# A change to a kernel

A Trainium2 kernel in raw Bass. Each change is traced through the code before it is run; then its result is given, and at the end why.

## The inputs

From the reference program:

~~~python
D_MODEL = 1024
BATCH = 1
SEQ = 1024
DEPTH = 2
EPS = 1e-5
ATTN_HEADS = 8
ATTN_KV_HEADS = 2
HEAD_DIM = 64
WINDOW = 128
ATTN_BLOCK = 128
ATTN_WIDTH = ATTN_HEADS * HEAD_DIM
KV_WIDTH = ATTN_KV_HEADS * HEAD_DIM
POOL_WINDOWS = (2, 4, 8, 16)
POOL_GROUPS = 4
POOL_WIDTH = D_MODEL // 2
POOL_GROUP_DIM = POOL_WIDTH // POOL_GROUPS
AP_IN = ATTN_WIDTH + 2 * KV_WIDTH + POOL_WIDTH
AP_OUT = ATTN_WIDTH + POOL_WIDTH
SSD_INNER = 2 * D_MODEL
SSD_HEAD_DIM = 64
SSD_HEADS = SSD_INNER // SSD_HEAD_DIM
SSD_GROUPS = 4
SSD_STATE = 128
SSD_CONV = 4
SSD_CHUNK = 128
SSD_CONV_DIM = SSD_INNER + 2 * SSD_GROUPS * SSD_STATE
SSD_IN = 2 * SSD_INNER + 2 * SSD_GROUPS * SSD_STATE + SSD_HEADS
FFN_HIDDEN = -(-8 * D_MODEL // (3 * 256)) * 256
N_EVEN = (DEPTH + 1) // 2
N_ODD = DEPTH // 2
kernel_name = "hybrid_swa_sink_pool_ssd_trunk"
_drawn_inputs = setup_inputs
def setup_inputs(seed: int = 0) -> dict:
    key = jax.random.key(seed)
    ks = jax.random.split(key, 24)
    f32 = jnp.float32
    def nrm(k, shape, scale):
        return jax.random.normal(k, shape, f32) * scale
    x = jax.random.normal(ks[0], (BATCH, SEQ, D_MODEL), f32)
    mix_norm_w = 1.0 + nrm(ks[1], (DEPTH, D_MODEL), 0.1)
    ap_w_in = nrm(ks[2], (N_EVEN, D_MODEL, AP_IN), D_MODEL ** -0.5)
    ap_sinks = nrm(ks[3], (N_EVEN, ATTN_HEADS), 0.5)
    pool_w = nrm(ks[4], (N_EVEN, POOL_GROUPS, POOL_GROUP_DIM, POOL_GROUP_DIM), POOL_GROUP_DIM ** -0.5)
    pool_scale = 1.0 + nrm(ks[5], (N_EVEN, POOL_WIDTH), 0.1)
    ap_w_out = nrm(ks[6], (N_EVEN, AP_OUT, D_MODEL), AP_OUT ** -0.5)
    ssd_w_in = nrm(ks[7], (N_ODD, D_MODEL, SSD_IN), D_MODEL ** -0.5)
    ssd_conv_w = nrm(ks[8], (N_ODD, SSD_CONV, SSD_CONV_DIM), SSD_CONV ** -0.5)
    ssd_conv_b = nrm(ks[9], (N_ODD, SSD_CONV_DIM), 0.02)
    dt0 = jnp.exp(jax.random.uniform(ks[10], (N_ODD, SSD_HEADS), f32, math.log(1e-3), math.log(1e-1)))
    ssd_dt_bias = dt0 + jnp.log(-jnp.expm1(-dt0))
    ssd_A_log = jnp.log(jax.random.uniform(ks[11], (N_ODD, SSD_HEADS), f32, 1.0, 16.0))
    ssd_D = 1.0 + nrm(ks[12], (N_ODD, SSD_HEADS), 0.1)
    ssd_norm_w = 1.0 + nrm(ks[13], (N_ODD, SSD_INNER), 0.1)
    ssd_w_out = nrm(ks[14], (N_ODD, SSD_INNER, D_MODEL), SSD_INNER ** -0.5)
    ffn_norm_w = 1.0 + nrm(ks[15], (DEPTH, D_MODEL), 0.1)
    w_gate = nrm(ks[16], (DEPTH, D_MODEL, FFN_HIDDEN), D_MODEL ** -0.5)
    w_up = nrm(ks[17], (DEPTH, D_MODEL, FFN_HIDDEN), D_MODEL ** -0.5)
    w_down = nrm(ks[18], (DEPTH, FFN_HIDDEN, D_MODEL), FFN_HIDDEN ** -0.5)
    final_norm_w = 1.0 + nrm(ks[19], (D_MODEL,), 0.1)
    return {"x": x, "mix_norm_w": mix_norm_w, "ap_w_in": ap_w_in, "ap_sinks": ap_sinks,
            "pool_w": pool_w, "pool_scale": pool_scale, "ap_w_out": ap_w_out,
            "ssd_w_in": ssd_w_in, "ssd_conv_w": ssd_conv_w, "ssd_conv_b": ssd_conv_b,
            "ssd_dt_bias": ssd_dt_bias, "ssd_A_log": ssd_A_log, "ssd_D": ssd_D,
            "ssd_norm_w": ssd_norm_w, "ssd_w_out": ssd_w_out, "ffn_norm_w": ffn_norm_w,
            "w_gate": w_gate, "w_up": w_up, "w_down": w_down, "final_norm_w": final_norm_w}
def setup_inputs(seed=0):
    import zlib
    import numpy as np
    out = dict(_drawn_inputs(seed))
    spreads = {}
    factors = {'ap_sinks': 8.0, 'ssd_conv_b': 2.99}
    for name, (base, spread) in spreads.items():
        noise = np.random.default_rng([zlib.crc32(name.encode()), seed]).standard_normal(out[name].shape)
        drawn = base * np.exp(spread * noise) if base else spread * noise
        out[name] = __import__('jax').numpy.asarray(drawn.astype(out[name].dtype))
    for name, factor in factors.items():
        out[name] = (out[name] * factor).astype(out[name].dtype)
    return out
~~~

## The kernel

This version passes the check below. Parts that the changes do not touch are left out, as marked.

~~~python
from contextlib import ExitStack
import concourse.bass as bass
from concourse import mybir
F32 = mybir.dt.float32
F32R = mybir.dt.float32r
ALU = mybir.AluOpType
ACT = mybir.ActivationFunctionType
AX_X = mybir.AxisListType.X
P = 128
EPS = 1e-5
NEG = -1e30
WINDOWS = (2, 4, 8, 16)
KV_HEADS, HEADS, HEAD_DIM = 2, 8, 64
PAD = 16
# ... lines 15 to 17 left out
BANK = 512
class Tally:
    def __init__(self, **starts):
        self.n = dict(starts)
        self.i, self.per, self.start = None, {}, {}
    def count(self, name, more=0):
        v = self.n[name] + more
        return v if self.i is None or not self.per.get(name) else self.i * self.per[name] + v
    def add(self, name, k=1):
        self.n[name] += k
    def enter(self, i, **per):
        self.i, self.per, self.start = i, per, dict(self.n)
    def leave(self, trips):
        for name, v in self.n.items():
            per = v - self.start[name]
            assert per == self.per.get(name, 0), (name, per)
            self.n[name] = self.start[name] + per * trips
        self.i = None
def trunk(nc, x, mix_norm_w, ap_w_in, ap_sinks, pool_w, pool_scale, ap_w_out, ssd_w_in, ssd_conv_w,
          ssd_conv_b, ssd_dt_bias, ssd_A_log, ssd_D, ssd_norm_w, ssd_w_out, ffn_norm_w, w_gate, w_up,
          w_down, final_norm_w, out):
    S, DM = x.shape[1], x.shape[2]
    NT = S // P
    NK = DM // P
# ... lines 42 to 45 left out
    FB = 2
    ROUNDS = NF // FB
    INNER = ssd_w_out.shape[1]
    SH = ssd_D.shape[1]
    PH = INNER // SH
    G = 4
    HG = SH // G
    BG = INNER // P // G
    CONV = ssd_conv_w.shape[1]
    CC = ssd_conv_w.shape[2]
    NCB = BG + 2
    assert S == NT * P == 1024 and DM == 1024 and NF == FB * ROUNDS and HG == 8 and BG == 4
    assert CONV == 4 and P == 128 and ap_w_in.shape[2] == AW + 2 * P + 4 * P
    GC_TAP, GC_BIAS = 0, NCB * CONV
    GC_D, GC_NW = GC_BIAS + NCB, GC_BIAS + NCB + BG
    GC_DT = GC_NW + BG
    GC_ACS, GC_DS, GC_CD = GC_DT + NT * HG, GC_DT + 2 * NT * HG, GC_DT + 3 * NT * HG
# ... lines 63 to 70 left out
    with ExitStack() as ctx:
        def sb(name, shape, dt=F32):
            return ctx.enter_context(nc.sbuf_tensor(name, shape, dt))
        def sem(name):
            return ctx.enter_context(nc.semaphore(name))
        xres = sb("xres", [P, NT, DM])
        xn_hi = sb("xn_hi", [P, NK, S], F32R)
        xn_lo = sb("xn_lo", [P, NK, S], F32R)
        raw = [sb(f"w_raw{i}", [P, DM]) for i in range(RAW_SLOTS)]
        w_hi = [sb(f"w_hi{i}", [P, DM], F32R) for i in range(SPLIT_SLOTS)]
        w_lo = [sb(f"w_lo{i}", [P, DM], F32R) for i in range(SPLIT_SLOTS - 1)]
        slot5_at = [nc.sbuf_base - SPLIT_SLOTS * 4 * DM, nc.sbuf_base]
# ... lines 83 to 96 stand in the diff
        ssq, std, rstd = small[:, 76:84], small[:, 84:92], small[:, 92:100]
        row_max, neg_max, row_sum, sink_exp = (
            [small[:, a + 4 * r:a + 4 * r + 4] for r in range(3)] for a in (100, 112, 124, 136))
# ... lines 100 to 107 stand in the diff
            for d in shape:
                n *= d
# ... lines 110 to 116 stand in the diff
        kT = at("kT", 4 * S, [S + P])
        v_ch = at("v_ch", 3 * S, [S])
        vt = at("vt", 4 * S + (S + P), [NT + 1, P])
        UO = 4 * S + 2 * (NT + 1) * P
# ... lines 121 to 126 stand in the diff
        h_lo = at("h_lo", 3072, [FB, S], F32R)
        gate = [at(f"gate{i}", 5120 + i * BANK, [BANK]) for i in range(2)]
# ... lines 129 to 131 left out
        wdt = at("wdt", 10240, [NK, SH])
        wdt_hi = at("wdt_hi", 10496, [NK, SH], F32R)
# ... lines 134 to 142 stand in the diff
        cbm = [at(f"cbm{i}", 4736 + i * P, [P]) for i in range(2)]
        eacs = [at(f"eacs{i}", 4992 + i * BANK, [BG, P]) for i in range(2)]
        state, decayed = at("state", 6016, [HG * PH]), at("decayed", 6528, [HG * PH])
        y_hi = at("y_hi", 0, [BG, S], F32R)
        sq = [[at(f"sq{h}{b}", b * S + BANK if h == 0 else 4 * S + b * BANK, [BANK]) for b in range(BG)]
              for h in range(2)]
        zs = [at(f"zs{b}", b % 2 * BANK, [BANK], origin=slot5_at[b // 2]) for b in range(BG)]
        norm_w3, junk3 = at("norm_w3", 0, [DM], origin=slot5_at[0]), at("junk3", 0, [DM], origin=slot5_at[1])
# ... lines 151 to 163 stand in the diff
        def flat(ap):
            return ap.rearrange("p a b -> p (a b)")
        def f(ap):
            return ap.bitcast(F32)
        NA = 18
        RP, GP = 3 * FB, NCB + 2 * BG
# ... lines 170 to 179 left out
        class Piece:
            def __init__(self, n, i=None, per=0, turns=1):
                self.n, self.i, self.per = n, i, per
                all_ = [n + t * per for t in range(turns)]
                self.slot, self.raw = seq[n]
                assert all(seq[m] == seq[n] for m in all_)
                def back(m, which):
                    return next((d for d in range(1, m + 1) if seq[m - d][which] == seq[m][which]), None)
                def least(which):
                    got = [back(m, which) for m in all_]
                    return None if got[0] is None else min(got)
                self.slot_back, self.raw_back = least(0), least(1)
                def parts(m):
                    return sum(2 if k in halves else 1 for k in range(m + 1) if seq[k][1] == self.raw)
                self.parts = parts(n)
                self.parts_per = parts(n + per) - parts(n) if turns > 1 else 0
            def count(self, more=0):
                return self.n + more if self.i is None else self.i * self.per + (self.n + more)
            def raw_count(self):
                return 16 * self.parts if self.i is None else self.i * (16 * self.parts_per) + 16 * self.parts
# ... lines 200 to 202 left out
        pair_freed = sem("pair_freed")
        out_full = sem("out_full")
        out_added = sem("out_added")
        x_loaded = [sem(f"x_loaded{t}") for t in range(NT)]
        norm_w_loaded, const_loaded, wdt_loaded = sem("norm_w_loaded"), sem("const_loaded"), sem("wdt_loaded")
        masks_ready = sem("masks_ready")
# ... lines 209 to 221 left out
        h_hi_done, h_split = sem("h_hi_done"), sem("h_split")
        wdt_hi_done, wdt_split = sem("wdt_hi_done"), sem("wdt_split")
# ... lines 224 to 230 stand in the diff
        state_ready = sem("state_ready")
        states_full, yoff_full, ydiag_full = sem("states_full"), sem("yoff_full"), sem("ydiag_full")
        yoff_read, y_ready = sem("yoff_read"), sem("y_ready")
# ... lines 234 to 247 left out
        def _(sp):
            def load(piece, *srcs):
                if piece.raw_back is not None:
                    sp.wait_ge(lo_done, piece.count(1 - piece.raw_back))
                dst = raw[piece.raw]
                if len(srcs) == 2 and srcs[0].shape[0] == P:
                    v = dst[:, :].rearrange("p (k c) -> p k c", c=P)
                    for h, s in enumerate(srcs):
                        sp.dma_start(v[:, :, h * HEAD_DIM:(h + 1) * HEAD_DIM], s).then_inc(raw_ready[piece.raw], 16)
                elif len(srcs) == 2:
                    for h, s in enumerate(srcs):
                        sp.dma_start(dst[h * HEAD_DIM:(h + 1) * HEAD_DIM, :], s).then_inc(raw_ready[piece.raw], 16)
                else:
                    s = srcs[0]
                    d = dst[:, :] if len(s.shape) == 2 else dst[:, :].rearrange("p (k c) -> p k c", c=P)
                    sp.dma_start(d, s).then_inc(raw_ready[piece.raw], 16)
            NB = CC // P
            def load_constants():
                for dst, src in ((stage[0:CONV * NB, 0, :], ssd_conv_w[0].rearrange("t (b p) -> (t b) p", p=P)),
# ... lines 267 to 272 left out
                    sp.dma_start(dst, src).then_inc(const_loaded, 16)
# ... lines 274 to 277 left out
            srcs += [(ap_w_out[0, AW + b * P:AW + (b + 1) * P, :],) for b in range(4)]
            srcs += [tuple(ap_w_out[0, h * HEAD_DIM:(h + 1) * HEAD_DIM, :] for h in (i, i + 4)) for i in range(4)]
# ... lines 280 to 285 stand in the diff
                rows = wd.rearrange("(j p) n -> p j n", p=P)
                with sp.Fori(0, ROUNDS) as i:
                    for b in range(FB):
                        for m, w in enumerate((wg, wu)):
# ... lines 290 to 296 left out
            blocks = w_in[:, 0:(dtc // P) * P].rearrange("(k p) (j c) -> p k j c", p=P, c=P)
            rows = ssd_w_out[0].rearrange("(j p) n -> p j n", p=P)
# ... lines 299 to 317 stand in the diff
            pool.memset(eps[:, :], EPS).then_inc(masks_ready, 1)
# ... lines 319 to 325 stand in the diff
                               pattern=[[1, P]], channel_multiplier=-1).then_inc(masks_ready, 1)
            pool.affine_select(out=masks[:, 1, 0:P], in_=masks[:, 1, 0:P], compare_op=ALU.is_ge, fill=NEG, base=-1,
                               pattern=[[1, P]], channel_multiplier=-1).then_inc(masks_ready, 1)
            for m in range(2):
                pool.affine_select(out=masks[:, m, P:2 * P], in_=masks[:, m, P:2 * P], compare_op=ALU.is_ge, fill=NEG,
                                   base=0, pattern=[[-1, P]], channel_multiplier=1).then_inc(masks_ready, 1)
            def lo(piece):
                pool.wait_ge(hi_done, piece.count(1))
                pool.tensor_tensor(w_lo[piece.slot][:, :], raw[piece.raw][:, :], f(w_hi[piece.slot][:, :]),
                                   ALU.subtract).then_inc(lo_done, 1)
# ... lines 336 to 345 left out
            for n in range(10 + LEAD + 2, NA):
                lo(Piece(n))
            def ffn(layer):
                with pool.Fori(0, ROUNDS) as i:
                    for k in range(RP):
# ... lines 351 to 356 stand in the diff
                piece = in_group(g)
                for k in range(NCB + 3):
                    lo(piece(k))
                for c in range(NT):
# ... lines 361 to 364 left out
                    pool.wait_ge(xdt_ready, t.count("chunk", c + 1))
                    if c:
                        pool.wait_ge(states_full, t.count("chunk", c))
                    pool.tensor_tensor(heads(xds), heads(xdt[c % 2]), factor(GC_DS), ALU.mult).then_inc(xds_ready, 1)
                    if c:
                        pool.wait_ge(state_ready, t.count("chunk", c))
# ... lines 371 to 391 left out
            ssd_group(G - 1)
            ffn(1)
        @block.scalar
        def _(act):
# ... lines 396 to 405 stand in the diff
                act.wait_ge(raw_ready[piece.raw], piece.raw_count())
                act.activation(w_hi[piece.slot][:, :], raw[piece.raw][:, :], ACT.Copy).then_inc(hi_done, 1)
            def square(tt, waste=junk):
                act.activation(waste[:, :], xres[:, tt, :], ACT.Square, accum_out=ssq[:, tt:tt + 1]).then_inc(ssq_ready, 1)
# ... lines 410 to 413 left out
            def norm(wait_tile, beside={}, waste=junk, tail=NT - 2):
                unit0 = t.n["unit"]
                def xhi(tt):
                    if tt < tail:
                        act.wait_ge(pair_full, unit0 + tt + 1)
                        src = pair(unit0 + tt)
                    else:
                        act.wait_ge(tail_full, t.count("tail", 1))
                        src = tail_pair(tt)
                        t.add("tail")
                    act.activation(xn_hi[:, :, tt * P:(tt + 1) * P], src.rearrange("p a (b c) -> p (a b) c", c=P), ACT.Copy)\
                        .then_inc(xn_hi_done, 1)
                for tt in range(NT):
                    wait_tile(tt)
                    square(tt, waste)
                    if tt in beside:
                        hi(beside[tt])
                    if tt >= 3:
                        xhi(tt - 3)
# ... lines 433 to 441 stand in the diff
            act.wait_ge(const_ready, 1)
            for b in range(4):
                act.wait_ge(pair_full, t.count("unit", 1))
                act.activation(xn_hi[:, 4 + b, :], flat(pair(t.n["unit"])), ACT.Copy, scale=p_scale[:, b:b + 1])\
# ... lines 446 to 448 left out
            def exps(j):
# ... lines 450 to 454 left out
                act.activation(sink_exp[r], sink_exp[r], ACT.Exp).then_inc(p_ready, 1)
            def v_hi(j):
                rows = slice(64 * (j % 2), 64 * (j % 2) + 64)
                act.wait_ge(v_full, j + 1)
                act.activation(xn_hi[rows, 0:QH, (j // 2) * P:(j // 2 + 1) * P],
                               ps[rows, 6, :].rearrange("p (h q) -> p h q", q=P), ACT.Copy).then_inc(cat_hi_done, 1)
# ... lines 461 to 513 left out
            norm_after_outs({k: Piece(SSD0 + k) for k in range(1, LEAD)})
            act.wait_ge(dts_v, 1)
            act.activation(D[2][:, :, :], D[1][:, :, :], ACT.Exp, scale=-1.0).then_inc(dts_a, 1)
            act.activation(exp_a, exp_a, ACT.Exp).then_inc(dts_a, 1)
# ... lines 518 to 525 stand in the diff
                               d[:, :, :].rearrange("p c s -> p (c s)").rearrange("p (g k) -> p g k", g=G), ACT.Exp)\
                    .then_inc(dts_a, 1)
            t.add("unit")
            def ssd_group(g, last=False):
                piece = in_group(g)
                hi(piece(LEAD))
                act.wait_ge(gc_ready, t.count("group", 1))
                for k in range(NCB):
                    act.wait_ge(pair_full, t.count("unit", 1))
                    act.activation(acc[k % 2][:, :], flat(pair(t.n["unit"])), ACT.Identity,
                                   scale=gc[:, GC_TAP + k * CONV + CONV - 1:GC_TAP + k * CONV + CONV],
                                   bias=gc[:, GC_BIAS + k:GC_BIAS + k + 1]).then_inc(acc_ready, 1)
                    if k < 4:
                        hi(piece(LEAD + 1 + k))
                    act.wait_ge(pair_freed, t.count("unit", 1))
                    dst = (BT[:, :], CT[:, :])[k] if k < 2 else yx[:, k - 2, :]
                    act.activation(dst, acc[k % 2][:, :], ACT.Silu).then_inc(silu_done, 1)
                    t.add("unit")
                    t.add("conv")
                def silu_z(n):
                    act.wait_ge(z_full, t.count("z", n + 1))
# ... lines 547 to 574 stand in the diff
                                   scale=gc[:, GC_NW + b:GC_NW + b + 1]).then_inc(y_hi_done, 1)
                def root(h):
                    act.wait_ge(ssq_full, t.count("ssq", h + 1))
                    act.activation(rms[:, 4 * h:4 * h + 4], ps[:, CB + h, 0:4], ACT.Sqrt, scale=1.0 / (BG * P),
                                   bias=eps[:, :]).then_inc(rms_rooted, 1)
                act.wait_ge(ydiag_full, t.count("chunk"))
# ... lines 581 to 598 left out
                if last:
                    norm_after_outs({NT - 1: piece(GP + 1)}, junk3)
                    for k in range(2, LEAD):
                        hi(piece(GP + k))
                else:
                    t.add("out", 2 * NT)
# ... lines 605 to 611 stand in the diff
            ssd_group(G - 1, True)
            act.wait_ge(xn_ready, 4 * NT)
            load_norm_w(final_norm_w)
# ... lines 615 to 628 left out
        def _(pe):
# ... lines 630 to 682 left out
            def rows(bank, n, parts):
                tok, col = slice(n // 2 * P, (n // 2 + 1) * P), slice(n % 2 * BANK, (n % 2 + 1) * BANK)
# ... lines 685 to 688 left out
            def outputs(parts, with_norm=False, before=None):
                for n in range(2 * NT):
                    if before:
                        before(n)
# ... lines 693 to 699 stand in the diff
            for k in range(2):
                pe.wait_ge(lo_done, k + 1)
                firsts.append(begin_unit())
                if k == 0:
                    pe.wait_ge(pair_freed, NT // 2)
# ... lines 705 to 713 left out
            for k in range(2):
                columns(firsts[k][:, 1, :], Piece(k), 1).then_inc(pair_full, 1)
# ... lines 716 to 774 left out
            def gate_up(n0, i, turns, tail_xn=None):
                for b in range(FB):
                    gu = [Piece(n0 + 2 * b + m, i, RP, turns) for m in range(2)]
                    pe.wait_ge(lo_done, gu[1].count(1))
                    for half in range(2):
# ... lines 780 to 783 left out
                        columns(p[:, 1, :], gu[1], half).then_inc(pair_full, 1)
# ... lines 785 to 787 left out
            def down(n0, i, turns, with_norm=False):
                pe.wait_ge(lo_done, Piece(n0 + 5, i, RP, turns).count(1))
                def hidden_split(n):
                    if n % NT == 0:
                        pe.wait_ge(h_split, t.count("gu", n // NT - 1))
                outputs([(h_hi[:, b, :], h_lo[:, b, :], 4 + b) for b in range(FB)], with_norm, hidden_split)
            def ffn(layer, with_norm, tail_xn):
                n0 = FFN_AT[layer]
                gate_up(n0, None, 1, tail_xn)
                with pe.Fori(0, ROUNDS - 1) as i:
                    t.enter(i, unit=2 * FB, gu=2 * FB, out=2 * NT)
                    down(n0, i, ROUNDS - 1)
                    gate_up(n0 + RP, i, ROUNDS - 1)
# ... lines 801 to 807 stand in the diff
                tok = slice(half * BANK, (half + 1) * BANK)
                for k in range(NK):
                    ins = mm3(p[0:SH, half, :], wdt_hi[:, k, :], wdt_lo[:, k, :], xn_hi[:, k, tok], xn_lo[:, k, tok],
# ... lines 811 to 819 left out
            pe.wait_ge(pair_freed, dt_units)
# ... lines 821 to 823 left out
            columns(b_unit[:, 1, :], Piece(SSD0), 1).then_inc(pair_full, 1)
            pe.wait_ge(lo_done, SSD0 + 2)
            c_unit = begin_unit()
            columns(c_unit[:, 0, :], Piece(SSD0 + 1), 0)
# ... lines 828 to 834 stand in the diff
            def ssd_group(g, last=False):
                piece = in_group(g)
                for k in range(2, NCB):
                    project(piece(k))
                t.add("conv", NCB)
                def z_unit(n):
                    if n < BG:
                        pe.wait_ge(lo_done, piece(NCB + n).count(1))
# ... lines 843 to 846 left out
                    columns(ps[:, Z_BANK, :], piece(NCB + n % BG), int(n < BG)).then_inc(z_full, 1)
                def token_major(c):
                    tok = slice(c * P, (c + 1) * P)
                    if c:
                        pe.wait_ge(cb_freed, t.count("chunk", c))
                    pe.matmul(ps[:, CB, 0:P], BT[:, tok], CT[:, tok], start=True, stop=True)
                    pe.transpose(ps[:, CB, P:2 * P], BT[:, tok], ident[:, :]).then_inc(cb_full, 1)
                    if c:
                        pe.wait_ge(xdt_ready, t.count("chunk", c))
# ... lines 856 to 875 stand in the diff
                    tok = slice(c * P, (c + 1) * P)
                    if c + 1 < NT:
                        token_major(c + 1)
                    pe.wait_ge(xds_ready, t.count("chunk", c + 1))
                    if c:
                        pe.wait_ge(state_ready, t.count("chunk", c))
                    pe.matmul(ps[:, STATES, :], btok[:, :], xds[:, :], start=True, stop=True).then_inc(states_full, 1)
                    if c:
                        pe.wait_ge(yoff_read, t.count("chunk", c))
                        for b in range(BG):
# ... lines 886 to 899 stand in the diff
                    elif c == NT - 1:
                        z_unit(NT - 1)
                t.add("chunk", NT)
# ... lines 903 to 910 left out
                for n in range(2 * NT):
                    tok, col = slice(n // 2 * P, (n // 2 + 1) * P), slice(n % 2 * BANK, (n % 2 + 1) * BANK)
                    if n == NT:
                        pe.wait_ge(y_split, t.count("z", 2 * BG))
                    for b in range(BG):
                        if n == 0:
                            pe.wait_ge(y_split, t.count("z", b + 1))
                            pe.wait_ge(lo_done, piece(NCB + BG + b).count(1))
# ... lines 919 to 940 left out
        def _(dve):
# ... lines 942 to 954 left out
            def add_out(scale=None):
                n = t.n["out"] % (2 * NT)
                tt, half = n // 2, n % 2
# ... lines 958 to 976 left out
            def norm(n_norm, outs=None, xn=xn, norm_w=norm_w, tail=NT - 2):
                unit0, tail0 = t.n["unit"], t.n["tail"]
                def make(tt):
                    if tt - 2 >= tail:
                        dve.wait_ge(tail_full, tail0 + tt - 1 - tail)
                    elif tt >= 2:
                        dve.wait_ge(pair_full, unit0 + tt - 1)
                    normed(n_norm, tt, xn[tt % 2], norm_w).then_inc(xn_ready, 1)
                def lo(tt):
                    dve.wait_ge(xn_hi_done, NT * n_norm + tt + 1)
                    tok = slice(tt * P, (tt + 1) * P)
                    src = pair(unit0 + tt) if tt < tail else tail_pair(tt)
                    ins = dve.tensor_tensor(xn_lo[:, :, tok], src.rearrange("p a (b c) -> p (a b) c", c=P),
                                            f(xn_hi[:, :, tok]), ALU.subtract)
                    if tt < tail:
                        freed(ins)
                    else:
                        ins.then_inc(tail_split, 1)
                        t.add("tail")
                for tt in range(NT):
                    if outs:
                        outs(tt)
                    if tt >= 1:
                        make(tt - 1)
                    if tt >= 3:
                        lo(tt - 3)
                make(NT - 1)
                for tt in range(NT - 3, NT):
                    lo(tt)
# ... lines 1006 to 1012 stand in the diff
            c0, c1 = ps[:, 4, 0:(CONV + 1) * NB], ps[:, 4, P:P + G * BG + 4]
            for tap in range(CONV + 1):
                for k in range(2):
                    j = tap * NB + INNER // P + k * G
                    col = GC_TAP + k * CONV + tap if tap < CONV else GC_BIAS + k
                    dve.tensor_copy(gconst[:, :, col], c0[:, j:j + G])
                for b in range(BG):
                    col = GC_TAP + (2 + b) * CONV + tap if tap < CONV else GC_BIAS + 2 + b
# ... lines 1021 to 1027 left out
            dve.tensor_copy(p_scale, c1[:, G * BG:G * BG + 4]).then_inc(const_ready, 1)
            for b in range(4):
# ... lines 1030 to 1036 left out
                src, shift, n = u[b], 1, 0
                while shift < w:
                    dst = win[n % 2]
                    step(dve.tensor_tensor(dst[:, PAD:], src[:, PAD:], src[:, PAD - shift:PAD + S - shift], ALU.add))
                    src, shift, n = dst, 2 * shift, n + 1
# ... lines 1042 to 1106 left out
                    freed(dve.tensor_tensor(hid[k % 2][:, :], pair(t.n["unit"])[:, 1, :], gate[k % 2][:, :], ALU.mult))
# ... lines 1108 to 1122 left out
            dtv, w1, eq, dA, dm, lu = D[0], D[3], D[5], D[6], D[6], D[7]
# ... lines 1124 to 1129 left out
            dve.scalar_tensor_tensor(D[1][:, :, :], dtv[:, :, :], -1.0, dtv[:, :, :], ALU.mult, ALU.max).then_inc(dts_v, 1)
# ... lines 1131 to 1138 left out
            step(dve.tensor_tensor(lu[:, :, :], lu[:, :, :], dm[:, :, :], ALU.mult))
            step(dve.tensor_tensor(lu[:, :, :], lu[:, :, :], eq[:, :, :], ALU.add))
            step(dve.scalar_tensor_tensor(dtv[:, :, :], dtv[:, :, :], 0.0, lu[:, :, :], ALU.max, ALU.add))
# ... lines 1142 to 1157 stand in the diff
                              flat_g(D[7][:, :, :].rearrange("p c s -> p (c s)")), acs, ALU.subtract).then_inc(dts_v, 1)
            dve.wait_ge(dts_a, 6)
# ... lines 1160 to 1168 stand in the diff
                    full = unit()
                    dve.wait_ge(acc_ready, t.count("conv", 1))
# ... lines 1171 to 1179 left out
                def token_major(c):
                    dve.wait_ge(cb_full, t.count("chunk", c + 1))
                    if c == 0:
                        dve.wait_ge(silu_done, t.count("conv"))
                    dve.tensor_tensor(cbm[c % 2][:, :], ps[:, CB, 0:P], f(tri[:, :]), ALU.mult)
                    if c:
                        dve.wait_ge(states_full, t.count("chunk", c))
                    dve.tensor_copy(btok[:, :], ps[:, CB, P:2 * P]).then_inc(cb_freed, 1)
                    dve.wait_ge(xsT_full, t.count("chunk", c + 1))
                    if c >= 2:
                        dve.wait_ge(ydiag_full, t.count("chunk", c - 1))
                    dve.tensor_tensor(xdt[c % 2][:, :].rearrange("p (h d) -> p h d", d=PH),
                                      ps[:, XS, :].rearrange("p (h d) -> p h d", d=PH),
                                      gc[:, GC_DT + c * HG:GC_DT + (c + 1) * HG].unsqueeze(2).to_broadcast([P, HG, PH]),
                                      ALU.mult).then_inc(xdt_ready, 1)
                def gate_first_half(b):
                    dve.wait_ge(z_done, t.count("z", BG + b + 1))
                    dve.tensor_tensor(yx[:, b, 0:BANK], ps[:, Z_BANK, :], yx[:, b, 0:BANK], ALU.mult).then_inc(z_gated, 1)
# ... lines 1198 to 1211 stand in the diff
                    if BG <= c < NT - 1:
                        if c == BG:
                            dve.wait_ge(y_ready, t.count("chunk", BG))
                        gate_first_half(c - BG)
                    dve.wait_ge(states_full, t.count("chunk", c + 1))
                    if c:
                        dve.wait_ge(decayed_ready, t.count("carry", c))
                        dve.wait_ge(yoff_full, t.count("carry", c))
# ... lines 1220 to 1226 stand in the diff
                        dve.tensor_tensor(e2, ps[:, YOFF, :], e2, ALU.mult).then_inc(yoff_read, 1)
                        dve.wait_ge(yoff_read, t.count("chunk", c + 1))
                        dve.wait_ge(ydiag_full, t.count("chunk", c + 1))
                        step(dve.tensor_tensor(e2, ps[:, YDIAG, :], e2, ALU.add))
                    else:
                        dve.wait_ge(ydiag_full, t.count("chunk", c + 1))
                        dve.tensor_copy(e2, ps[:, YDIAG, :]).then_inc(yoff_read, 1)
                        dve.wait_ge(yoff_read, t.count("chunk", c + 1))
# ... lines 1235 to 1237 left out
                    ins.then_inc(y_ready, 1)
# ... lines 1239 to 1241 left out
                def lo(b, h):
                    half = slice(h * BANK, (h + 1) * BANK)
                    dve.wait_ge(y_hi_done, t.count("z", BG * h + b + 1))
                    dve.scalar_tensor_tensor(y_lo[:, b, half], yx[:, b, half], gc[:, GC_NW + b:GC_NW + b + 1],
                                             f(y_hi[:, b, half]), ALU.mult, ALU.subtract).then_inc(y_split, 1)
# ... lines 1247 to 1310 left out
~~~

## The check

Each version is built for the chip and then run in the instruction-level simulator with its race detector on. The run must end, and the outputs must be finite and agree with the reference within bounds. A version can fail by a data race, a semaphore race, a deadlock, NaN or inf, wrong values, a read of memory that it has not written, or a refusal by the build. The simulator fills memory that was never written with NaN and refuses most reads of bytes that still belong to an earlier tile.

## Change 1, to the kernel above

~~~diff
--- before.py
+++ after.py
@@ -83,14 +83,8 @@
         w_lo.append(sb("w_lo5", [P, DM], F32R))
         ident = sb("ident", [P, P])
         tri = sb("tri", [P, P], F32R)
-        ones = sb("ones", [P, P], F32R)
         gconst = sb("gconst", [P, G, GC])
-        gda_at = nc.sbuf_base
-        gda_hi = sb("gda_hi", [P, G, NT * HG], F32R)
-        gda_lo = sb("gda_lo", [P, G, NT * HG], F32R)
         gc = sb("gc", [P, GC])
-        da_hi = sb("da_hi", [P, NT * HG], F32R)
-        da_lo = sb("da_lo", [P, NT * HG], F32R)
         small = sb("small", [P, 176])
         eps = sb("eps", [P, 1])
         sink, dt_bias, exp_a, p_scale = small[:, 0:8], small[:, 8:40], small[:, 40:72], small[:, 72:76]
@@ -100,8 +94,8 @@
         rms = small[:, 148:156]
         inv_count, one_col, neg_sink = small[:, 156:172], small[:, 172:173], sb("neg_sink", [P, 8])
         shared_at = nc.sbuf_base
-        assert shared_at % 32 == 0 and gda_at % 32 == 0
-        SHARED = 7 * S + 4 * S + P
+        assert shared_at % 32 == 0
+        SHARED = 12 * S
         sb("shared", [P, SHARED])
         def at(name, start, shape, dt=F32, origin=shared_at):
             n = 1
@@ -110,7 +104,6 @@
             assert origin != shared_at or start + n <= SHARED
             return nc.alloc_sbuf_tensor_at(name, [P] + shape, dt, offset=origin + 4 * start)
         norm_w = at("norm_w", 0, [DM])
-        masks = at("masks", 0, [2, 2 * P], origin=gda_at)
         stage = at("stage", 3072, [2, P])
         rep = at("rep", 3072 + 2 * P, [SH])
         qT = at("qT", 0, [4, S])
@@ -121,6 +114,7 @@
         u = [at(f"u{b}", UO + b * (PAD + S), [PAD + S]) for b in range(4)]
         win = [at(f"win{i}", 4 * S + i * (S + P), [PAD + S]) for i in range(2)]
         pool_wt = at("pool_wt", UO + 4 * (PAD + S), [4, P])
+        masks = at("masks", UO + 4 * (PAD + S) + 4 * P, [2, 2 * P])
         prob = [at(f"prob{r}", UO + r * 1024, [QH, 2 * P]) for r in range(3)]
         probT = at("probT", UO + 3 * 1024, [2, QH, P])
         h_hi = at("h_hi", 1024, [FB, S], F32R)
@@ -134,9 +128,13 @@
         wdt_lo = at("wdt_lo", 10752, [NK, SH], F32R)
         dtT = at("dtT", 2048 + 256, [S])
         D = [at(f"dtmp{i}", 2048 + i * 256, [NT, SH]) for i in range(8)]
+        gda_hi = at("gda_hi", 4 * S, [G * NT * HG], F32R)
+        gda_lo = at("gda_lo", 4 * S + G * NT * HG, [G * NT * HG], F32R)
+        sumT = at("sumT", 4 * S + 2 * G * NT * HG, [2, P])
+        ones = at("ones", 10240 + 3 * NK * SH, [P], F32R)
         BT, CT = at("BT", 0, [S]), at("CT", 1024, [S])
         acc = [at(f"acc{i}", 2048 + i * 1024, [S]) for i in range(2)]
-        mdec = at("mdec", 2048, [HG, P])
+        mdec = [at(f"mdec{i}", (11 * S, 2048)[i], [HG, P]) for i in range(2)]
         xdt = [at(f"xdt{i}", 3072 + i * BANK, [HG * PH]) for i in range(2)]
         xds = at("xds", 4096, [HG * PH])
         btok = at("btok", 4608, [P])
@@ -151,13 +149,15 @@
         xn3 = [at(f"xn3{i}", 5 * S + i * DM, [DM]) for i in range(2)]
         yx = at("yx", 7 * S, [BG, S])
         y_lo = at("y_lo", 7 * S, [BG, S], F32R)
+        decay_sums = nc.dram_tensor("decay_sums", (G, NT, HG * P), F32, kind="Internal").ap()
         ps = ctx.enter_context(nc.psum_tensor("ps", [P, 8, BANK], F32))
         def tail_pair(tt):
             return ps[:, 4 + 2 * (tt % 2):6 + 2 * (tt % 2), :]
-        CB, XS, DECAY = 2, 3, 0
+        CB, XS = 2, 3
         YDIAG, YOFF, Z_BANK, STATES = 4, 5, 6, 7
         HI_AFTER_CHUNK = {0: 9, 1: 10, 4: 11, 5: 12, 6: 13}
         LO_AFTER_CHUNK = {1: 9, 2: 10, 5: 11, 6: 12, 7: 13}
+        DECAY_AFTER_PIECE = {10: (2, 3), 12: (4, 5, 6, 7)}
         SSQ_AFTER_OUT = (0, 3)
         def pair(n):
             return ps[:, 2 * (n % 2):2 * (n % 2) + 2, :]
@@ -224,7 +224,9 @@
         dts_v, dts_a = sem("dts_v"), sem("dts_a")
         gc_ready = sem("gc_ready")
         acc_ready, silu_done = sem("acc_ready"), sem("silu_done")
-        cb_full, xsT_full, bc_full = sem("cb_full"), sem("xsT_full"), sem("bc_full")
+        cb_full, xsT_full = sem("cb_full"), sem("xsT_full")
+        sumT_ready, sums_stored = sem("sumT_ready"), sem("sums_stored")
+        decay_loaded = [sem("decay_loaded0"), sem("decay_loaded1")]
         cb_freed, xdt_ready, m_ready = sem("cb_freed"), sem("xdt_ready"), sem("m_ready")
         relu_done, dec_ready, e_ready = sem("relu_done"), sem("dec_ready"), sem("e_ready")
         xds_ready, decayed_ready = sem("xds_ready"), sem("decayed_ready")
@@ -280,6 +282,9 @@
             for n, s in enumerate(srcs):
                 load(Piece(n), *s)
                 if n == 1:
+                    for tt in range(NT // 2, NT):
+                        sp.dma_start(xres[:, tt, :], x[0, tt * P:(tt + 1) * P, :]).then_inc(x_loaded[tt], 16)
+                if n == 3:
                     load_constants()
             def ffn(layer):
                 wg, wu, wd = w_gate[layer], w_up[layer], w_down[layer]
@@ -299,19 +304,39 @@
             def ssd_group(g):
                 piece = in_group(g)
                 firsts = [g + bc_, g + cc_] + [g * BG + xc + b for b in range(BG)] + [g * BG + zc + b for b in range(BG)]
-                for k, j in enumerate(firsts):
-                    load(piece(k), blocks[:, :, bass.ds(j, 1), :].rearrange("p k j c -> p k (j c)"))
-                for b in range(BG):
-                    load(piece(NCB + BG + b), rows[:, bass.ds(g * BG + b, 1), :].rearrange("p j n -> p (j n)"))
+                def load_decay(c):
+                    if c >= 2:
+                        sp.wait_ge(ydiag_full, t.count("chunk", c - 1))
+                    src = decay_sums[g:g + 1, c, :] if isinstance(g, int) else decay_sums[bass.ds(g, 1), c, :]
+                    sp.dma_start(mdec[c % 2][:, :, :].rearrange("p h l -> p (h l)"), src.to_broadcast([P, HG * P]))\
+                        .then_inc(decay_loaded[c % 2], 16)
+                for k in range(GP):
+                    if k < NCB + BG:
+                        load(piece(k), blocks[:, :, bass.ds(firsts[k], 1), :].rearrange("p k j c -> p k (j c)"))
+                    else:
+                        b = k - NCB - BG
+                        load(piece(k), rows[:, bass.ds(g * BG + b, 1), :].rearrange("p j n -> p (j n)"))
+                    if k == 7:
+                        sp.wait_ge(sums_stored, 16)
+                        load_decay(0)
+                    if k == 8:
+                        sp.wait_ge(silu_done, t.count("silu", NCB - 1))
+                        load_decay(1)
+                    for c in DECAY_AFTER_PIECE.get(k, ()):
+                        load_decay(c)
+                t.add("chunk", NT)
+                t.add("silu", NCB)
+            t = Tally(chunk=0, silu=0)
             with sp.Fori(0, G - 1) as g:
+                t.enter(g, chunk=NT, silu=NCB)
                 ssd_group(g)
+                t.leave(G - 1)
             ssd_group(G - 1)
             ffn(1)
         @block.gpsimd
         def _(pool):
             pool.memset(ident[:, :], 0.0).then_inc(masks_ready, 1)
             pool.memset(f(tri[:, :]), 1.0).then_inc(masks_ready, 1)
-            pool.memset(f(ones[:, :]), 1.0).then_inc(masks_ready, 1)
             pool.memset(masks[:, 1, :], 0.0).then_inc(masks_ready, 1)
             pool.memset(masks[:, 0, P:2 * P], 0.0).then_inc(masks_ready, 1)
             pool.memset(one_col, 1.0).then_inc(masks_ready, 1)
@@ -319,7 +344,7 @@
             pool.memset(masks[:, 0, 0:P], NEG).then_inc(masks_ready, 1)
             for j in range(PAD):
                 pool.memset(inv_count[:, j:j + 1], 1.0 / (j + 1)).then_inc(masks_ready, 1)
-            pool.wait_ge(masks_ready, 8 + PAD)
+            pool.wait_ge(masks_ready, 7 + PAD)
             pool.affine_select(out=ident[:, :], in_=ident[:, :], compare_op=ALU.not_equal, fill=1.0, base=0,
                                pattern=[[-1, P]], channel_multiplier=1).then_inc(masks_ready, 1)
             pool.affine_select(out=tri[:, :], in_=f(tri[:, :]), compare_op=ALU.is_ge, fill=0.0, base=0,
@@ -351,6 +376,7 @@
                         lo(Piece(FFN_AT[layer] + k, i, RP, ROUNDS))
             ffn(0)
             pool.wait_ge(wdt_hi_done, 1)
+            pool.memset(f(ones[:, :]), 1.0).then_inc(wdt_split, 1)
             pool.tensor_tensor(wdt_lo[:, :, :], wdt[:, :, :], f(wdt_hi[:, :, :]), ALU.subtract).then_inc(wdt_split, 1)
             t = Tally(chunk=0, carry=0, sq=0, added=0)
             def ssd_group(g):
@@ -396,10 +422,11 @@
             def load_norm_w(w):
                 act.dma_start(norm_w[:, :], w.rearrange("(a n) -> a n", a=1).to_broadcast([P, DM]))\
                     .then_inc(norm_w_loaded, 16)
-            load_norm_w(mix_norm_w[0])
-            for tt in range(NT):
+            for tt in range(NT // 2):
+                if tt == 1:
+                    load_norm_w(mix_norm_w[0])
                 act.dma_start(xres[:, tt, :], x[0, tt * P:(tt + 1) * P, :]).then_inc(x_loaded[tt], 16)
-            t = Tally(unit=0, out=0, tile=0, chunk=0, half=0, conv=0, z=0, gu=0, tail=0, group=0, ssq=0)
+            t = Tally(unit=0, out=0, tile=0, chunk=0, loaded=0, conv=0, z=0, gu=0, tail=0, group=0, ssq=0)
             def hi(piece, free=None, count=None):
                 if free is not None:
                     act.wait_ge(free, count)
@@ -433,9 +460,9 @@
                 for tt in range(NT - 3, NT):
                     xhi(tt)
                 t.add("unit", tail)
-            act.wait_ge(masks_ready, PAD + 13)
-            hi(Piece(0))
-            norm(lambda tt: act.wait_ge(x_loaded[tt], 16), {2: Piece(1), 4: Piece(2), 6: Piece(3)}, tail=NT // 2)
+            act.wait_ge(masks_ready, PAD + 12)
+            norm(lambda tt: act.wait_ge(x_loaded[tt], 16), {1: Piece(0), 3: Piece(1), 5: Piece(2), 7: Piece(3)},
+                 tail=NT // 2)
             for k in range(10):
                 t.add("unit", 2 if k == 7 else 1)
                 hi(Piece(k + LEAD), pair_full, t.count("unit"))
@@ -518,8 +545,11 @@
             act.wait_ge(dts_v, 2)
             act.activation(D[4][:, :, :], D[3][:, :, :], ACT.Ln).then_inc(dts_a, 1)
             act.wait_ge(dts_v, 3)
-            act.activation(gda_hi[:, :, :].rearrange("p g (c h) -> p g c h", h=HG),
+            act.activation(gda_hi[:, :].rearrange("p (g c h) -> p g c h", g=G, h=HG),
                            D[6][:, :, :].rearrange("p c (g h) -> p g c h", h=HG), ACT.Copy).then_inc(dts_a, 1)
+            act.wait_ge(sumT_ready, 1)
+            act.dma_start(decay_sums.rearrange("g c (h l) -> (g c h) l", l=P).rearrange("(a r) l -> r a l", r=P), sumT[:, :, :])\
+                .then_inc(sums_stored, 16)
             act.wait_ge(dts_v, 5)
             for d, first in ((D[3], GC_DS), (D[7], GC_CD)):
                 act.activation(gconst[:, :, first:first + NT * HG],
@@ -547,28 +577,29 @@
                     act.activation(zs[n][:, :] if n < BG else ps[:, Z_BANK, :], ps[:, Z_BANK, :], ACT.Silu)\
                         .then_inc(z_done, 1)
                 for c in range(NT):
+                    m = mdec[c % 2]
+                    act.wait_ge(decay_loaded[c % 2], t.count("loaded", 16 * (c // 2 + 1)))
+                    if c >= 2:
+                        act.wait_ge(y_ready, t.count("chunk", c - 1))
+                    for odd in range(2):
+                        rows = slice(64 * odd, 64 * odd + 64)
+                        ins = act.activation(eacs[c % 2][rows, :, :], m[rows, odd::2, :], ACT.Exp)
+                    ins.then_inc(e_ready, 1)
+                    act.wait_ge(e_ready, t.count("chunk", c + 1))
+                    for h in range(HG):
+                        col = GC_ACS + c * HG + h
+                        ins = act.activation(m[:, h, :], m[:, h, :], ACT.Relu, scale=-1.0, bias=gc[:, col:col + 1])
+                    ins.then_inc(relu_done, 1)
+                    act.wait_ge(relu_done, t.count("chunk", c + 1))
                     for hf in range(2):
-                        act.wait_ge(bc_full, t.count("half", 1))
-                        bc = ps[:, DECAY + hf, :].rearrange("p (h l) -> p h l", l=P)
-                        if hf == 0 and c >= 2:
-                            act.wait_ge(y_ready, t.count("chunk", c - 1))
-                        for odd in range(2):
-                            rows = slice(64 * odd, 64 * odd + 64)
-                            ins = act.activation(eacs[c % 2][rows, 2 * hf:2 * hf + 2, :], bc[rows, odd::2, :], ACT.Exp)
-                        ins.then_inc(e_ready, 1)
-                        act.wait_ge(e_ready, t.count("half", 1))
-                        for h in range(4):
-                            col = GC_ACS + c * HG + 4 * hf + h
-                            ins = act.activation(bc[:, h, :], bc[:, h, :], ACT.Relu, scale=-1.0, bias=gc[:, col:col + 1])
-                        ins.then_inc(relu_done, 1)
-                        t.add("half")
-                        act.wait_ge(relu_done, t.count("half"))
-                        act.activation(bc, bc, ACT.Exp, scale=-1.0).then_inc(dec_ready, 1)
+                        four = m[:, 4 * hf:4 * hf + 4, :]
+                        act.activation(four, four, ACT.Exp, scale=-1.0).then_inc(dec_ready, 1)
                     if c < NT - 1:
                         silu_z(c)
                     if c in HI_AFTER_CHUNK:
                         hi(piece(HI_AFTER_CHUNK[c]))
                 t.add("chunk", NT)
+                t.add("loaded", 16 * NT // 2)
                 def split(b, h):
                     act.activation(sq[h][b][:, :], yx[:, b, h * BANK:(h + 1) * BANK], ACT.Square).then_inc(sq_ready, 1)
                     act.activation(y_hi[:, b, h * BANK:(h + 1) * BANK], yx[:, b, h * BANK:(h + 1) * BANK], ACT.Copy,
@@ -605,7 +636,7 @@
                     for k in range(1, LEAD):
                         hi(piece(GP + k), out_full, t.count("out"))
             with act.Fori(0, G - 1) as g:
-                t.enter(g, unit=NCB, conv=NCB, z=2 * BG, chunk=NT, half=2 * NT, out=2 * NT, group=1,
+                t.enter(g, unit=NCB, conv=NCB, z=2 * BG, chunk=NT, loaded=16 * NT // 2, out=2 * NT, group=1,
                         ssq=2)
                 ssd_group(g)
                 t.leave(G - 1)
@@ -693,7 +724,7 @@
                     rows(begin_out(), n, parts).then_inc(out_full, 1)
                     if with_norm and n % 2 and n // 2 >= 2:
                         norm_T(n // 2 - 2)
-            pe.wait_ge(masks_ready, 13 + PAD)
+            pe.wait_ge(masks_ready, 12 + PAD)
             for tt in range(NT // 2):
                 norm_T(tt)
             firsts = []
@@ -801,7 +832,7 @@
                     t.leave(ROUNDS - 1)
                 down(n0 + RP * (ROUNDS - 1), None, 1, with_norm)
             ffn(0, True, xn)
-            pe.wait_ge(wdt_split, 1)
+            pe.wait_ge(wdt_split, 2)
             p = begin_unit()
             dt_units = t.count("unit")
             def dt_rows(half):
@@ -828,7 +859,10 @@
             pe.wait_ge(dts_v, 4)
             for m, w in enumerate((tri, ones)):
                 for n, d in enumerate((gda_hi, gda_lo)):
-                    ins = pe.matmul(ps[:, 5 + m, 0:G * NT * HG], w[:, :], d[:, :, :].rearrange("p g k -> p (g k)"),
+                    pe.matmul(ps[:, 5 + m, 0:G * NT * HG], w[:, :], d[:, :], start=n == 0, stop=n == 1)
+            for r in range(2):
+                for n, d in enumerate((gda_hi, gda_lo)):
+                    ins = pe.matmul(ps[:, 7, r * P:(r + 1) * P], d[:, r * P:(r + 1) * P], tri[:, :],
                                     start=n == 0, stop=n == 1)
             ins.then_inc(sums_full, 1)
             columns(c_unit[:, 1, :], Piece(SSD0 + 1), 1).then_inc(pair_full, 1)
@@ -856,20 +890,8 @@
                     for b in range(BG):
                         ins = pe.transpose(ps[:, XS, b * P:(b + 1) * P], yx[:, b, tok], ident[:, :])
                     ins.then_inc(xsT_full, 1)
-                def decay_sums(c):
-                    for hf in range(2):
-                        if c:
-                            pe.wait_ge(m_ready, t.count("half", 2 * c + hf - 1))
-                        for h in range(4):
-                            for n, d in enumerate((da_hi, da_lo)):
-                                col = c * HG + 4 * hf + h
-                                ins = pe.matmul(ps[:, DECAY + hf, h * P:(h + 1) * P],
-                                                d[:, col:col + 1].to_broadcast([P, P]), tri[:, :], start=n == 0, stop=n == 1)
-                        ins.then_inc(bc_full, 1)
                 pe.wait_ge(out_added, t.count("out"))
                 z_unit(0)
-                pe.wait_ge(pair_freed, t.count("unit", -1))
-                decay_sums(0)
                 pe.wait_ge(silu_done, t.count("conv"))
                 token_major(0)
                 for c in range(NT):
@@ -886,14 +908,12 @@
                             ins = pe.matmul(ps[:, YOFF, b * P:(b + 1) * P], state[:, b * P:(b + 1) * P], CT[:, tok],
                                             start=True, stop=True)
                         ins.then_inc(yoff_full, 1)
-                    if c + 1 < NT:
-                        decay_sums(c + 1)
                     pe.wait_ge(m_ready, t.count("half", 2 * c + 2))
                     if c:
                         pe.wait_ge(y_ready, t.count("chunk", c))
                     for h in range(HG):
                         ins = pe.matmul(ps[64 * (h % 2):64 * (h % 2) + 64, YDIAG, (h // 2) * P:(h // 2 + 1) * P],
-                                        xdt[c % 2][:, h * PH:(h + 1) * PH], mdec[:, h, :], start=True, stop=True)
+                                        xdt[c % 2][:, h * PH:(h + 1) * PH], mdec[c % 2][:, h, :], start=True, stop=True)
                     ins.then_inc(ydiag_full, 1)
                     if c < NT - 2:
                         z_unit(c + 1)
@@ -1006,7 +1026,7 @@
             def two_outs(tt):
                 add_out()
                 add_out()
-            dve.wait_ge(masks_ready, 13 + PAD)
+            dve.wait_ge(masks_ready, 12 + PAD)
             norm(0, tail=NT // 2)
             dve.wait_ge(const_T, 1)
             NB = CC // P
@@ -1142,16 +1162,18 @@
             dve.scalar_tensor_tensor(dA[:, :, :], dtv[:, :, :], -1.0, tiles(exp_a), ALU.mult, ALU.mult).then_inc(dts_v, 1)
             def by_group(d):
                 return d[:, :, :].rearrange("p c (g h) -> p g c h", h=HG)
+            def flat_g(ap):
+                return ap.rearrange("p (g k) -> p g k", g=G)
             def group_major(ap):
                 return ap.rearrange("p g (c h) -> p g c h", h=HG)
             dve.tensor_copy(group_major(gconst[:, :, GC_DT:GC_DT + NT * HG]), by_group(dtv))
             dve.wait_ge(dts_a, 4)
-            dve.tensor_tensor(group_major(gda_lo[:, :, :]), by_group(dA), group_major(f(gda_hi[:, :, :])), ALU.subtract)\
+            dve.tensor_tensor(group_major(flat_g(gda_lo[:, :])), by_group(dA), group_major(flat_g(f(gda_hi[:, :]))),
+                              ALU.subtract)\
                 .then_inc(dts_v, 1)
             dve.wait_ge(sums_full, 1)
             acs = gconst[:, :, GC_ACS:GC_ACS + NT * HG]
-            def flat_g(ap):
-                return ap.rearrange("p (g k) -> p g k", g=G)
+            dve.tensor_copy(sumT[:, :, :], ps[:, 7, 0:2 * P].rearrange("p (r l) -> p r l", l=P)).then_inc(sumT_ready, 1)
             dve.tensor_copy(acs, flat_g(ps[:, 5, 0:G * NT * HG]))
             step(dve.tensor_copy(D[7][:, :, :].rearrange("p c s -> p (c s)"), ps[:, 6, 0:G * NT * HG]))
             dve.tensor_tensor(flat_g(D[3][:, :, :].rearrange("p c s -> p (c s)")),
@@ -1160,9 +1182,7 @@
             def ssd_group(g, last=False):
                 def group(ap):
                     return (ap[:, g:g + 1, :] if last else ap[:, bass.ds(g, 1), :]).rearrange("p g k -> p (g k)")
-                dve.tensor_copy(gc[:, :], group(gconst))
-                dve.tensor_copy(da_hi[:, :], group(f(gda_hi[:, :, :])))
-                dve.tensor_copy(da_lo[:, :], group(f(gda_lo[:, :, :]))).then_inc(gc_ready, 1)
+                dve.tensor_copy(gc[:, :], group(gconst)).then_inc(gc_ready, 1)
                 t.add("group")
                 dve.wait_ge(gc_ready, t.count("group"))
                 for k in range(NCB):
@@ -1198,14 +1218,12 @@
                 token_major(0)
                 for c in range(NT):
                     tok = slice(c * P, (c + 1) * P)
-                    if c:
-                        dve.wait_ge(ydiag_full, t.count("chunk", c))
                     for hf in range(2):
                         dve.wait_ge(dec_ready, t.count("half", 2 * c + hf + 1))
                         if hf == 0:
                             dve.wait_ge(cb_freed, t.count("chunk", c + 1))
-                        dve.tensor_tensor(mdec[:, 4 * hf:4 * hf + 4, :], ps[:, DECAY + hf, :].rearrange("p (h l) -> p h l", l=P),
-                                          cbm[c % 2][:, :].unsqueeze(1).to_broadcast([P, 4, P]), ALU.mult)\
+                        four = mdec[c % 2][:, 4 * hf:4 * hf + 4, :]
+                        dve.tensor_tensor(four, four, cbm[c % 2][:, :].unsqueeze(1).to_broadcast([P, 4, P]), ALU.mult)\
                             .then_inc(m_ready, 1)
                     if c + 1 < NT:
                         token_major(c + 1)
@@ -1220,7 +1238,7 @@
                         dve.tensor_tensor(state[:, :], ps[:, STATES, :], decayed[:, :], ALU.add).then_inc(state_ready, 1)
                     else:
                         dve.tensor_copy(state[:, :], ps[:, STATES, :]).then_inc(state_ready, 1)
-                    dve.wait_ge(e_ready, t.count("half", 2 * c + 2))
+                    dve.wait_ge(e_ready, t.count("chunk", c + 1))
                     e = eacs[c % 2]
                     e2 = e[:, :, :].rearrange("p b l -> p (b l)")
                     if c:
~~~

### Trace

1. The hunks, in order.
 - Removes `ones`, `gda_hi/lo` and `da_hi/lo` as separate buffers. `SHARED` goes from 11392 to 12288 words.
 - `masks` moves to `UO + 4*(PAD+S) + 4*P`. `gda_*`, `sumT` and `ones` become shared views, `mdec` becomes two buffers, and DRAM `decay_sums` is new.
 - `DECAY` banks 0/1 go. New semaphores: `sumT_ready`, `sums_stored`, `decay_loaded[2]`.
 - SP loads x tiles 4..7 after piece 1, loads constants after piece 3, and runs `load_decay(c)` per chunk.
 - Pool: one memset fewer in `masks_ready`, and `ones` is set under `wdt_split`.
 - ACT: x tiles 0..3, shifted `hi` pieces, the `sumT` store, and exps in SBUF `mdec`.
 - PE: four more matmuls into bank 7; `decay_sums(c)` removed. DVE: `sumT` copy, in-place `mdec` product, `e_ready` counted per chunk.

2. Space. Removed: 128+512+128 = 768 words. Added: 896. Growth is 512 bytes. Known buffers: `xres`, `xn_hi`, `xn_lo` 98304; twelve split slots 49152 (the name `w_lo5` gives `SPLIT_SLOTS` 6); `ident`, `tri` 1024; `gconst` 4·294·4 = 4704; `gc` about 1184; `small` 704; `eps`, `neg_sink` about 64; shared 49152. Sum: 204288. With two raw slots it is 212480, against about 212,800, so a few hundred bytes remain. `RAW_SLOTS` is left out, but three would not have fitted before the change. It fits, tightly.

3. Layout. UO = 4096+2304 = 6400. `pool_wt` is 10560..11072 and `masks` 11072..11584. `u` ends at 10560 and `probT` at 10496, so `masks` survives attention. `ones` is 11008..11136, just past `wdt_lo` (10752..11008). `gda_hi` is 4096..4352, `gda_lo` ..4608, `sumT` 4608..4864, with D ending at 4096. `mdec[0]` is 11264..12288, just past `yx`; `mdec[1]` is 2048..3072, on `acc[0]`. Lines 129-131 are left out, so the exact places of `xn` and `junk` are unseen.

4. `masks_ready`. Memsets before the wait: ident, tri, masks 1, masks 0 upper, one_col, eps, masks 0 lower = 7, plus PAD. Five selects follow, total 12+PAD. ACT, PE and DVE wait for exactly that.

5. `ones`: memset +1 and `wdt_lo` +1, and PE waits `wdt_split` 2. Both increments are needed, so completion order does not matter. Masks were last used long before, in attention.

6. Does the start hang with two raw slots? SP loads 0 and 1 without a wait, then x 4..7. Load 2 waits `lo_done` 1, from `hi(Piece(0))` at tt=1, which needs only x0 and x1 from ACT's queue. Load 3 waits for piece 1, tt=3. Constants follow. PE's pair after `norm_T(3)` needs `lo_done` 2 and `pair_freed` 4, neither behind tt=7. No cycle appears.

7. The sums. `matmul(ps[:,7,rP:..], d[:, rP:..], tri)` gives out[a,l] = sum over k≤l of d[k, rP+a], since tri is 1 where l-k≥0. Row q = rP+a = g·64+c·8+h. The DRAM view "(a r) l -> r a l" with r=128 puts partition = q mod 128 and middle = q div 128, matching `sumT`'s [P, 2, P]. Each `start` clears bank 7's bits only after the previous column group has finished. Is bank 7 free? PE is past `dts_v` 4, after DVE's tail splits. The next write is STATES, behind `xds_ready`, hence behind DVE's copy.

8. Is `sumT` overwritten while its store DMA reads it? `btok` is 4608.. and `cbm[0]` 4736.., written by DVE in `token_major(0)` after `silu_done` 6. DVE never waits `sums_stored`. With LEAD = 4, ACT runs `hi(piece(8))` at conv k=3, and SP issues piece 8 only after `sp.wait_ge(sums_stored, 16)` at k==7. Silus 3..5 therefore follow the store. That chain closes it. `gda` is read by PE before `sums_full`, so `xds` at 4096 comes later.

9. `load_decay(1)` over `acc[0]`: convs k=0,2,4 use it, and the fifth silu ends k=4. The wait is `silu` count 5; conv 5 uses `acc[1]` from 3072. Can silu 4 happen? It needs pieces up to 8, and piece 8 is loaded before that wait. Later groups count g·6+5, matching six silus per group.

10. `load_decay(0)` in group g+1 has no direct wait on the last reader of `mdec[0]`, PE chunk 6. Load 7 waits the low half of piece 5 of that same group. ACT's `hi` for it follows `hi(piece(GP+k), out_full, ...)`, and outputs follow every chunk on PE, whose matmuls complete in program order. Ordered.

11. Chunks. c=2 waits `ydiag_full` 1, c=3 waits 2, c=7 waits 6, each the last read of that buffer. ACT waits `decay_loaded[c%2]` 16, 16, 32, .. 64, and 64 per group matches the Tally. Two loads on one semaphore are never in flight together, as c+2 is issued after chunk c was consumed.

12. Hang in the middle? Load 10 waits piece 8's low, done before the chunks. Load 11 waits low 9 at Pool chunk 1. Load 12 waits low 10 at Pool chunk 2, with `hi` 10 after ACT chunk 1. None needs decay 4. Decays 4..7 then wait for ydiag 3..6. Load 13 waits low 11 (chunk 5), and its `hi` comes after chunk 6. Progress holds.

13. ACT on `m`: Exp to `eacs` maps head 2b+odd to block b as before. `e_ready` is waited before the in-place Relu, `relu_done` before Exp. DVE's product follows `dec_ready` 2c+hf+1, and PE waits `m_ready` 2c+2. The dropped `ydiag_full` wait on DVE protected the single `mdec`; now SP's wait does. `xdt` has its own. The dropped `pair_freed` wait on PE is covered by `silu_done`, since each silu waits `pair_freed`.

14. `y_hi` overlaps `mdec[1]`, but ACT waits `ydiag_full` for all chunks first. Operands are fp32 in SBUF; the broadcast is a DMA source, which may repeat.

15. Weighing: no fault stands. The riskiest access is the `btok`/`cbm` write over `sumT` during its store, closed by `sp.wait_ge(sums_stored, 16)` ahead of piece 8 and ACT's `hi` of that piece. Residual doubt lies in left-out lines (other `e_ready` or `masks_ready` waits, scratch places) and in the few hundred bytes of room. The forecast is a pass.

Verdict before the run: it passes the check (chance of passing: 81 in 100).

### Result

The version passed the check.

## Why change 1 passed

A near version deadlocked:

~~~text
DeadlockException: Deadlock detected!
simulate(): machine quiescent with 23 timeline(s) still parked — deadlock:
  core 0 I-1489: parked on SemWait { wait: SyncWait { sync_type: semaphore, id: 100, ant_name: Some("raw_ready0"), wait_mode: sem_ge_reg, wait_value: None, wait_reg: Some("Activation_tmp_1486") }, receive_overhead_ns: 8 }
  core 0 I-4753: parked on SemWait { wait: SyncWait { sync_type: semaphore, id: 151, ant_name: Some("silu_done"), wait_mode: sem_ge_reg, wait_value: None, wait_reg: Some("PE_tmp_4750") }, receive_overhead_ns: 29 }
[cut]
~~~

From that version to this one:

~~~diff
--- before.py
+++ after.py
@@ -320,4 +320,5 @@
                         sp.wait_ge(sums_stored, 16)
                         load_decay(0)
+                    if k == 8:
                         sp.wait_ge(silu_done, t.count("silu", NCB - 1))
                         load_decay(1)
~~~

The weakest place is SP's wait that guards `load_decay(1)`, which writes `mdec[1]` over `acc[0]`. It waits for `silu_done` at `NCB - 1`, the fifth silu of the group, and everything SP issues afterwards is held back. ACT runs `hi(piece(LEAD + 1 + k))` before silu k for `k < 4`. LEAD is not printed, but pieces 0..3 in the first norm followed by `Piece(k + LEAD)` fix it at 4. So ACT needs the load of piece 8 before the fourth silu.

In the near version the wait stood under `if k == 7:`, ahead of that load. Only three silus of the group could finish. ACT then waited for piece 8's data, SP for the fifth silu, and PE for silus. The message shows ACT parked on `raw_ready0` and PE on `silu_done`. That the raw wait is piece 8's, and that SP is among the cut entries, is likely.

With `if k == 8:` the load is issued first. `hi(piece(8))` runs, silus k=3 and k=4 follow, and the wait is met. The fifth silu also ends the last use of `acc[0]`, since k=5 uses `acc[1]`. The rule comes from the code: SP must not wait for progress that itself needs a load later in SP's own program.

The trace in hindsight. The forecast was right. Step 9 decided it: it asked "Can silu 4 happen?" and answered that it "needs pieces up to 8, and piece 8 is loaded before that wait", which is the order the near version broke. Step 8 used the same chain to protect `sumT`. Step 2 inferred two raw slots from space because `RAW_SLOTS` is left out, and steps 8 and 9 took LEAD as 4, which the printed piece numbers support. The pass settles the few hundred bytes of room, and the doubts about left-out scratch places and remaining semaphore waits, for this check only; no chip run is shown.

To carry over. When a wait is added to a queue that also issues loads, find what the awaited step consumes first and check that every load it needs is issued before the wait, not after it.
